# A change to a kernel

A Trainium2 kernel in Tile. Each change is traced through the code before it is run; then its result is given, and at the end why.

## The inputs

From the reference program:

~~~python
D_MODEL = 1024
BATCH = 1
SEQ = 256
DEPTH = 2
MEM_LEN = 256
CONV_CH = D_MODEL // 4
CONV_WIDTH = 31
CONV_PAD = (CONV_WIDTH - 1) // 2
DIFF_HEADS = 4
DIFF_W = D_MODEL // 2
DIFF_DV = DIFF_W // DIFF_HEADS
DIFF_DH = DIFF_DV // 2
DIFF_QK_W = DIFF_HEADS * 2 * DIFF_DH
MEM_HEADS = 4
MEM_W = D_MODEL // 4
MEM_DH = MEM_W // MEM_HEADS
MIX_W = CONV_CH + DIFF_W + MEM_W
IN_W = 2 * CONV_CH + 2 * DIFF_QK_W + DIFF_W + MEM_W
D_FF = 4 * D_MODEL
N_BUCKETS = 32
MAX_DISTANCE = 128
Q_BLOCK = 128
ALPHA = (2.0 * DEPTH) ** 0.25
BETA = (8.0 * DEPTH) ** -0.25
LN_EPS = 1e-5
DEPTH_2 = 1
CHUNK = 64
EPS = 1e-6
ATTN_HEADS = 16
HEAD_DIM = 64
Q_RANK = 256
KV_RANK = 128
IDX_HEADS = 16
IDX_DIM = 64
TOPK_MAX = 256
NUM_BUCKETS = 32
D_INNER = 2 * D_MODEL
SSD_HEADDIM = 64
SSD_HEADS = D_INNER // SSD_HEADDIM
SSD_GROUPS = 8
D_STATE = 128
CONV_W = 4
CONV_DIM = D_INNER + 2 * SSD_GROUPS * D_STATE
D_FF_2 = -(-8 * D_MODEL // (3 * 256)) * 256
IN_COLS = int(sum(IN_SIZES))
def setup_inputs(seed=0):
    out = dict(first_inputs(seed))
    for name, value in second_inputs(seed + 1).items():
        if name != "x":
            out[name + "_2"] = value
    return out
def setup_inputs(seed=0):
    import zlib
    import numpy as np
    out = dict(_drawn_inputs(seed))
    spreads = {}
    factors = {'conv_b': 7.12,
     'conv_ln_g': 8.0,
     'conv_ln_b': 8.0,
     'lambda_q1': 3.715,
     'lambda_k1': 3.048,
     'lambda_q2': 4.105,
     'lambda_k2': 4.213,
     'diff_norm_g': 8.0,
     'post_norm_mix_2': 3.797,
     'pre_norm_ffn_2': 2.833,
     'post_norm_ffn_2': 4.113,
     'q_norm_2': 5.859,
     'kv_norm_2': 8.0,
     'rel_bias_2': 4.253,
     'kidx_norm_2': 6.589,
     'conv_b_2': 8.0,
     'd_skip_2': 3.568,
     'ssd_norm_2': 4.002}
    for name, (base, spread) in spreads.items():
        noise = np.random.default_rng([zlib.crc32(name.encode()), seed]).standard_normal(out[name].shape)
        drawn = base * np.exp(spread * noise) if base else spread * noise
        out[name] = __import__('jax').numpy.asarray(drawn.astype(out[name].dtype))
    for name, factor in factors.items():
        out[name] = (out[name] * factor).astype(out[name].dtype)
    return out
~~~

## The kernel

This version passes the check below. Parts that the changes do not touch are left out, as marked.

~~~python
import math
from contextlib import ExitStack
import numpy as np
import concourse.bass as bass
import concourse.tile as tile
from concourse import mybir
from concourse.masks import make_identity
from concourse._compat import with_exitstack
import concourse._compat as _compat
def _quiet(msg, *args, **kwargs):
    pass
_compat.warn_once_per_call_stack = _quiet
_compat.log.warn_once_per_call_stack = _quiet
try:
    import concourse.bass as _b
    _b.log.warn_once_per_call_stack = _quiet
except Exception:
    pass
F32 = mybir.dt.float32
F32R = mybir.dt.float32r
BF16 = mybir.dt.bfloat16
I32 = mybir.dt.int32
AF = mybir.ActivationFunctionType
OP = mybir.AluOpType
AX = mybir.AxisListType
D = 1024
S = 256
NT = S // 128
KD = D // 128
DEPTH = 2
ALPHA = (2.0 * DEPTH) ** 0.25
LN_EPS = 1e-5
IN_W = 2304
D_FF = 4096
IN_COLS = 8688
RAW, SPLIT, CUT = 2, 4, 1024
STARTS = [0, 1, 2, 3, 4, 5, 6, 7, 8, 12, 16, 23, 32, 46, 64, 91]
def bucket_of(rel):
    n = abs(rel)
    return max(i for i in range(16) if n >= STARTS[i]) + (16 if rel > 0 else 0)
# ... lines 41 to 45 left out
    step = np.zeros((32, 4, 32), np.float32)
# ... lines 47 to 53 left out
    shp = np.zeros((128, 448), np.float32)
# ... lines 55 to 63 left out
    def cols(w, c0, n=256, k=8, k0=0):
        return w[128 * k0:128 * (k0 + k), c0:c0 + n].reshape(k, 128, n).transpose(1, 0, 2)
    def rows(w, i):
        return w[256 * i:256 * i + 256].reshape(2, 128, -1).transpose(1, 0, 2)
# ... lines 68 to 114 left out
COLS = [[("b_in", 36), ("conv_b", 4), ("diff_norm_g", 2), ("conv_b_2", 32), ("ssd_norm_2", 16), ("c_2", 8), ("q_norm_2", 2),
# ... lines 116 to 119 left out
COL_AT = {}
# ... lines 121 to 125 left out
ROWS = ["lambda_q1", "lambda_k1", "lambda_q2", "lambda_k2", "dt_bias_2", "a_log_2", "d_skip_2"]
# ... lines 127 to 129 left out
    wts = np.zeros((len(units), 128, 2048), np.float32)
# ... lines 131 to 146 left out
def unit_shapes():
    u = weight_units(lambda n, l: np.broadcast_to(np.float32(0), SHAPES[n]))
    return {k: (i, v.shape) for i, (k, v) in enumerate(u.items())}
SHAPES = {"w_mem_kv": (D, 512), "w_in": (D, IN_W), "w_out": (D, D), "w_up": (D, D_FF), "w_down": (D_FF, D),
          "w_in_2": (D, IN_COLS), "w_qidx_2": (256, 1024), "w_uq_2": (256, 2048), "w_uv_2": (16, 128, 64),
          "w_o_attn_2": (D, D), "w_o_ssd_2": (2048, D), "w_out_2": (D, D), "w_ffn_in_2": (D, 5632), "w_ffn_out_2": (2816, D)}
UNITS = unit_shapes()
def dram(ap, offset, dims):
    return bass.AP(tensor=ap.tensor, offset=ap.offset + offset, ap=dims)
class Kernel:
    def __init__(self, ctx, tc, a, out, dump=None):
        self.ctx, self.tc, self.nc, self.a, self.out = ctx, tc, tc.nc, a, out
        self.dump = dump or (lambda name, ap: None)
        self.pools = {}
        pool = self.pool(ctx)
        self.cst = pool("cst", 1)
        self.wts = pool("wts", 4)
        self.xp = pool("xp", 2)
        self.sm = pool("sm", 6)
        self.ps = pool("ps", 2, space=bass.MemoryType.PSUM)
        self.scr = pool("scr", 1, space=bass.MemoryType.DRAM)
    def pool(self, ctx):
        return lambda name, bufs, **kw: ctx.enter_context(self.tc.tile_pool(name=name, bufs=bufs, **kw))
    def ring(self, pool, **bufs):
        for tag, n in bufs.items():
            self.pools[tag] = (pool, n)
    def new(self, tag, shape, dt=F32):
        pool, n = self.pools[tag]
        return pool.tile(list(shape), dt, tag=tag, name=tag, bufs=n)
    def pair(self, tag, shape):
        return [self.new(tag, shape, F32R) for _ in range(2)]
    def small(self, n, dt=F32):
        return self.sm.tile([128, n], dt, tag=f"sm{n}", name=f"sm{n}", bufs=4 if n > 32 else 6)
    def acc(self, shape=(128, 512)):
        return self.ps.tile(list(shape), F32, tag="acc", name="acc", bufs=4)
    def mm(self, shape=(128, 2, 256)):
        return self.ps.tile(list(shape), F32, tag="mm", name="mm", bufs=2)
    def tr(self, shape=(128, 4, 128)):
        return self.ps.tile(list(shape), F32, tag="tr", name="tr", bufs=2)
    def weight(self, *key, lo_on=None, cut=CUT, parts=1):
# ... lines 187 to 190 left out
        raw = self.wts.tile([128, n], F32, tag="raw", name="raw", bufs=RAW)
# ... lines 192 to 194 left out
        hi = self.wts.tile(shape, F32R, tag="hi", name="hi", bufs=SPLIT)
        lo = self.wts.tile(shape, F32R, tag="lo", name="lo", bufs=SPLIT)
# ... lines 197 to 202 left out
    def mm3(self, out, l, r, start, stop):
        t = self.nc.tensor
        t.matmul(out=out, lhsT=l[0], rhs=r[0], start=start, stop=False)
        t.matmul(out=out, lhsT=l[0], rhs=r[1], start=False, stop=False)
        t.matmul(out=out, lhsT=l[1], rhs=r[0], start=False, stop=stop)
    def ws_unit(self, w, xT, p):
        nk = w[0].shape[1]
        for c in range(w[0].shape[-1] // 128):
            for k in range(nk):
                self.mm3(p[:, c, :], [q[:, k, 128 * c:128 * c + 128] for q in w], [q[:, k, :] for q in xT], k == 0, k == nk - 1)
    def tok_unit(self, w, xT, p, t):
        nk = w[0].shape[1]
        for k in range(nk):
            self.mm3(p, [q[:, k, 128 * t:128 * t + 128] for q in xT], [q[:, k, :] for q in w], k == 0, k == nk - 1)
    def tok_halves(self, ws, xT, p, t):
        for h in range(2):
            for k in range(4):
                self.mm3(p, [q[:, 4 * h + k, 128 * t:128 * t + 128] for q in xT], [q[:, k, :] for q in ws[h]],
                         h == 0 and k == 0, h == 1 and k == 3)
    def down(self, acc, xT, ks, w, t, first, last):
        for j, k in enumerate(ks):
            for c in range(2):
                self.mm3(acc[c], [q[:, k, 128 * t:128 * t + 128] for q in xT], [q[:, j, 512 * c:512 * c + 512] for q in w],
                         first and j == 0, last and j == len(ks) - 1)
    def rsqrt(self, v, n):
        vec = self.nc.vector
        y, t, u = self.small(n), self.small(n), self.small(n)
        self.nc.gpsimd.tensor_tensor(out=y, in0=v, in1=self.mhalf[:, 0:n], op=OP.pow)
        vec.tensor_tensor(out=t, in0=y, in1=y, op=OP.mult)
        vec.scalar_tensor_tensor(out=t, in0=t, scalar=-0.5, in1=v, op0=OP.mult, op1=OP.mult)
        vec.scalar_tensor_tensor(out=u, in0=t, scalar=1.5, in1=y, op0=OP.add, op1=OP.mult)
        return u
    def rms(self, ss, n, scale, eps):
        v = self.small(n)
        self.nc.vector.tensor_scalar(out=v, in0=ss, scalar1=scale, scalar2=eps, op0=OP.mult, op1=OP.add)
        return self.rsqrt(v, n)
    def ln_stats(self, parts, eps):
        vec = self.nc.vector
        st = self.small(6 * len(parts))
        for i, x in enumerate(parts):
            vec.bn_stats(out=st[:, 6 * i:6 * i + 6], in_=x)
        mv = self.small(2)
        vec.bn_aggr(out=mv, in_=st.rearrange("p (n s) -> p n s", n=len(parts)))
        v = self.small(1)
        vec.tensor_scalar(out=v, in0=mv[:, 1:2], scalar1=eps, scalar2=None, op0=OP.add)
        return mv, self.rsqrt(v, 1)
    def transposes(self, x, n):
        p = self.tr((128, n, 128))
        for i in range(n):
            self.nc.tensor.transpose(out=p[:, i, :], in_=x[:, i * 128:i * 128 + 128], identity=self.ident)
        return p
    def split(self, hi, lo, src):
        self.nc.scalar.activation(hi, src, AF.Copy)
        self.nc.vector.tensor_tensor(out=lo, in0=src, in1=hi.bitcast(F32), op=OP.subtract)
    def split_t(self, x, pair, k, t):
        p = self.transposes(x, 4)
        s = (slice(None), slice(k, k + 4), slice(128 * t, 128 * t + 128))
        self.split(pair[0][s], pair[1][s], p)
    def layer_norm(self, z, g, b, xT, t):
        vec = self.nc.vector
        h = [slice(0, 512), slice(512, 1024)]
        mv, r = self.ln_stats([z[:, s] for s in h], LN_EPS)
        for s in h:
            vec.scalar_tensor_tensor(out=z[:, s], in0=z[:, s], scalar=mv[:, 0:1], in1=g[:, s], op0=OP.subtract, op1=OP.mult)
        for i, s in enumerate(h):
            vec.scalar_tensor_tensor(out=z[:, s], in0=z[:, s], scalar=r, in1=b[:, s], op0=OP.mult, op1=OP.add)
            if xT is not None:
                self.split_t(z[:, s], xT, 4 * i, t)
    def row(self, ap, offset, n=D, eng=None):
        t = self.new("row", [128, n])
        (eng or self.nc.sync).dma_start(out=t, in_=dram(ap, offset, [[0, 128], [1, n]]))
        return t
    def col(self, name, i=0):
        tile_, n = COL_AT[name]
        return self.cols[:, tile_, n + i:n + i + 1]
    def constants(self):
        nc, vec, a, cst = self.nc, self.nc.vector, self.a, self.cst
        self.ident = cst.tile([128, 128], F32, name="ident")
        make_identity(nc, self.ident)
        self.mhalf = cst.tile([128, 8], F32, name="mhalf")
        nc.gpsimd.memset(self.mhalf, -0.5)
        self.shp = cst.tile([128, 448], F32, name="shp")
        self.cols = cst.tile([128, 4, 128], F32, name="cols")
    def columns(self):
        nc, vec, a, cst = self.nc, self.nc.vector, self.a, self.cst
        rows = self.new("t2", [128, 4, 128])
        nc.gpsimd.dma_start(out=rows, in_=a["cols"])
        p = self.transposes(rows.rearrange("p a b -> p (a b)"), 4)
        vec.tensor_copy(self.cols, p)
        self.scaled = cst.tile([128, 36], F32, name="scaled")
        vec.tensor_scalar(out=self.scaled, in0=self.cols[:, 0, 0:36], scalar1=0.125, scalar2=None, op0=OP.mult)
        self.dg = cst.tile([128, 2], F32, name="dg")
        brow = cst.tile([128, 96], F32, name="brow")
        nc.gpsimd.dma_start(out=brow, in_=dram(a["rows"], 512, [[0, 128], [1, 96]]))
        lam = self.new("t2", [128, 512])
        nc.gpsimd.dma_start(out=lam, in_=dram(a["rows"], 0, [[0, 128], [1, 512]]))
        nc.gpsimd.dma_start(out=self.shp, in_=a["shp"])
        self.dtb, self.al, self.dskip = brow[:, 0:32], brow[:, 32:64], brow[:, 64:96]
        pr = lam.rearrange("p (i j l d) -> p i j l d", i=2, j=2, l=2)
        e = self.small(4)
        vec.tensor_tensor(out=pr[:, :, 0], in0=pr[:, :, 0], in1=pr[:, :, 1], op=OP.mult)
        for i in range(2):
            vec.tensor_reduce(out=e[:, 2 * i:2 * i + 2], in_=pr[:, i, 0], axis=AX.X, op=OP.add)
        nc.scalar.activation(e, e, AF.Exp)
        self.nlam = cst.tile([128, 2], F32, name="nlam")
        vec.tensor_tensor(out=self.nlam, in0=e[:, 2:4], in1=e[:, 0:2], op=OP.subtract)
        for l in range(DEPTH):
            lam_init = 0.8 - 0.6 * math.exp(-0.3 * l)
            vec.tensor_scalar(out=self.nlam[:, l:l + 1], in0=self.nlam[:, l:l + 1], scalar1=-lam_init, scalar2=None, op0=OP.add)
            vec.tensor_scalar(out=self.dg[:, l:l + 1], in0=self.col("diff_norm_g", l), scalar1=1.0 - lam_init, scalar2=None, op0=OP.mult)
    def toeplitz(self):
        nc, a = self.nc, self.a
        hot = self.new("t2", [32, 512])
        nc.gpsimd.dma_start(out=hot, in_=a["hot"][:, 0:512])
        rb = self.cst.tile([32, 4], F32, name="rb")
        nc.gpsimd.dma_start(out=rb, in_=a["rel_bias"])
        p = self.mm((128, 512))
        nc.tensor.matmul(out=p[0:4, :], lhsT=rb, rhs=hot, start=True, stop=True)
        e = self.new("t2", [4, 512])
        nc.scalar.activation(e, p[0:4, :], AF.Copy)
        d = self.scr.tile([4, 512], F32, name="off")
        nc.gpsimd.dma_start(out=d, in_=e)
        rep = self.scr.tile([128, 2048], F32, name="off_rep")
        nc.gpsimd.dma_start(out=rep, in_=dram(d, 0, [[0, 128], [1, 2048]]))
        self.toep = self.b1.tile([128, 4, 384], F32, name="toep")
        nc.gpsimd.dma_start(out=self.toep, in_=dram(rep, 127, [[2047, 128], [512, 4], [1, 384]]))
    def load(self):
        nc, a = self.nc, self.a
        self.memT = self.pair("mh", [128, KD, S])
        ms = []
        for t in range(NT):
            m = self.new("s", [128, D])
            for h in range(2):
                nc.sync.dma_start(out=m[:, 512 * h:512 * h + 512], in_=a["mem"][0, t * 128:t * 128 + 128, 512 * h:512 * h + 512])
                self.split_t(m[:, 512 * h:512 * h + 512], self.memT, 4 * h, t)
            if t == 0:
                wv = self.weight("mem", 0, 1, parts=2)
        wk = self.weight("mem", 0, 0)
        self.x = []
        for t in range(NT):
            x = self.xp.tile([128, D], F32, name="x", tag="x")
            nc.sync.dma_start(out=x, in_=a["x"][0, t * 128:t * 128 + 128, :])
            self.x.append(x)
        g, b = self.row(a["emb_ln_g"], 0), self.row(a["emb_ln_b"], 0)
        self.xT = self.pair("xT", [128, KD, S])
        for t in range(NT):
            self.layer_norm(self.x[t], g, b, self.xT, t)
        self.kmT = self.b1.tile([128, 2, 2, S], F32, name="kmT")
        self.vm = self.b1.tile([128, 2, 2, 256], F32, name="vm")
        self.mem_kv(0, wk, wv)
        self.mem_kv(1, *[self.weight("mem", 1, i) for i in range(2)])
    def mem_kv(self, l, wk, wv):
        nc = self.nc
        p = self.mm()
        for t in range(NT):
            self.tok_unit(wv, self.memT, p[:, t, :], t)
        nc.scalar.activation(self.vm[:, l], p, AF.Copy)
        p = self.mm()
        self.ws_unit(wk, self.memT, p)
        nc.scalar.activation(self.kmT[:, l], p, AF.Copy)
    def conv_in(self, l):
        nc, vec, act = self.nc, self.nc.vector, self.nc.scalar
        bias = self.new("t2", [128, 512])
        nc.gpsimd.dma_start(out=bias, in_=dram(self.a["lay"], 1536 * l + 1024, [[0, 128], [1, 512]]))
        self.u = u = self.b1.tile([128, 2, 286], F32, name="u")
# ... lines 368 to 379 left out
    def chan(self, l, nm, c0, dst, bias, scale, **kw):
        for h in range(dst.shape[1] // 2):
            p = self.mm()
            self.ws_unit(self.weight(nm, l, h, **kw), self.xT, p)
            for c in range(2):
                self.nc.scalar.activation(dst[:, 2 * h + c, :], p[:, c, :], AF.Identity, bias=bias(18 * l + c0 + 2 * h + c), scale=scale)
    def values(self, l):
        nc, vec = self.nc, self.nc.vector
        ws = [self.weight("v", l, h, lo_on=nc.gpsimd) for h in range(2)]
        for t in range(NT):
            p = self.mm((128, 512))
            self.tok_halves(ws, self.xT, p, t)
            vec.tensor_tensor(out=self.v[t], in0=p, in1=self.cln[:, 512:1024], op=OP.add)
    def conv(self, l):
        vec, u = self.nc.vector, self.u
        self.cy = self.b1.tile([128, 2, 256], F32, name="cy")
        for c in range(2):
            y = self.cy[:, c, :]
            tap = lambda j: self.col("conv_w", 62 * l + 2 * j + c)
            vec.tensor_scalar(out=y, in0=u[:, c, 0:256], scalar1=tap(0), scalar2=self.col("conv_b", 2 * l + c), op0=OP.mult, op1=OP.add)
            for j in range(1, 31):
                vec.scalar_tensor_tensor(out=y, in0=u[:, c, j:j + 256], scalar=tap(j), in1=y, op0=OP.mult, op1=OP.add)
    def softmax_parts(self, s, mx, n):
        nm, sums = self.small(n), self.small(n)
        self.nc.vector.tensor_scalar(out=nm, in0=mx, scalar1=-1.0, scalar2=None, op0=OP.mult)
        for i in range(n):
            self.nc.scalar.activation(s[:, i, :], s[:, i, :], AF.Exp, bias=nm[:, i:i + 1], scale=1.0, accum_out=sums[:, i:i + 1])
        return sums
    def diff_scores(self, l, t, hp):
        nc, vec, act, pe = self.nc, self.nc.vector, self.nc.scalar, self.nc.tensor
# ... lines 410 to 427 left out
        vec.reciprocal(out=r, in_=sums)
        vec.tensor_scalar(out=c2, in0=r, scalar1=self.nlam[:, l:l + 1], scalar2=None, op0=OP.mult)
        return s, r, c2
    def diff_values(self, l, t, hp, s, r, c2):
        nc, vec, act, pe = self.nc, self.nc.vector, self.nc.scalar, self.nc.tensor
# ... lines 433 to 435 left out
        at = self.new("t2", [128, 2, 256])
# ... lines 437 to 455 left out
        vec.tensor_tensor(out=o, in0=po, in1=r[:, :, None].to_broadcast([128, 4, 128]), op=OP.mult)
        p = self.transposes(o.rearrange("p a b -> p (a b)"), 4)
        hi, lo = (q[:, 2:6, 128 * t:128 * t + 128] for q in self.mixT)
        act.activation(hi, p, AF.Identity, scale=self.dg[:, l:l + 1])
        vec.scalar_tensor_tensor(out=lo, in0=p, scalar=self.dg[:, l:l + 1], in1=hi.bitcast(F32), op0=OP.mult, op1=OP.subtract)
    def mem_attention(self, l, t):
        nc, vec, act, pe = self.nc, self.nc.vector, self.nc.scalar, self.nc.tensor
# ... lines 463 to 471 left out
        vec.tensor_scalar(out=nm, in0=mx, scalar1=-1.0, scalar2=None, op0=OP.mult)
# ... lines 473 to 476 left out
        vec.reciprocal(out=r, in_=sums)
# ... lines 478 to 489 left out
        vec.tensor_tensor(out=o.rearrange("p (i f) d -> p i f d", f=2), in0=po.rearrange("p (i f) d -> p i f d", f=2),
                          in1=rv[:, :, :, None].to_broadcast([128, 2, 2, 64]), op=OP.mult)
# ... lines 492 to 494 left out
    def conv_out(self, l, t):
        nc, vec, act, cln = self.nc, self.nc.vector, self.nc.scalar, self.cln
# ... lines 497 to 502 left out
        vec.scalar_tensor_tensor(out=z, in0=pf, scalar=mv[:, 0:1], in1=cln[:, 0:256], op0=OP.subtract, op1=OP.mult)
        vec.scalar_tensor_tensor(out=z, in0=z, scalar=r, in1=cln[:, 256:512], op0=OP.mult, op1=OP.add)
        act.activation(th, z, AF.Tanh, scale=0.5)
        vec.scalar_tensor_tensor(out=z, in0=th, scalar=1.0, in1=z, op0=OP.add, op1=OP.mult)
        p2 = self.transposes(z, 2)
        s = (slice(None), slice(0, 2), slice(128 * t, 128 * t + 128))
        hi, lo = self.mixT[0][s], self.mixT[1][s]
        act.activation(hi, p2, AF.Copy, scale=0.5)
        vec.scalar_tensor_tensor(out=lo, in0=p2, scalar=0.5, in1=hi.bitcast(F32), op0=OP.mult, op1=OP.subtract)
    def close(self, t, acc, alpha, g, b, xT):
        vec, z = self.nc.vector, self.x[t]
        for c in range(2):
            s = slice(512 * c, 512 * c + 512)
            if alpha is None:
                vec.tensor_tensor(out=z[:, s], in0=acc[c], in1=z[:, s], op=OP.add)
            else:
                vec.scalar_tensor_tensor(out=z[:, s], in0=z[:, s], scalar=alpha, in1=acc[c], op0=OP.mult, op1=OP.add)
        self.layer_norm(z, g, b, xT, t)
    def mixer_ops(self, l):
        nc, vec, gp, a = self.nc, self.nc.vector, self.nc.gpsimd, self.a
        self.cln = self.row(a["lay"], 1536 * l)
        self.v = [self.b1.tile([128, 512], F32, name="v", tag=f"v{t}") for t in range(NT)]
        self.kT = self.new("kq", [128, 4, S])
        self.qT = self.new("kq", [128, 4, S])
        self.qmT = self.b1.tile([128, 2, S], F32, name="qmT")
        self.conv_in(l)
        eighth = lambda c: self.scaled[:, c:c + 1]
        self.chan(l, "k", 8, self.kT, lambda c: self.col("b_in", c), 1.0)
        self.chan(l, "q", 4, self.qT, eighth, 0.125)
        self.mixT = self.pair("mh", [128, KD, S])
        d = [(0, 0), (0, 1), (1, 0), (1, 1)]
        st = self.diff_scores(l, 0, 0)
        self.values(l)
        for n, (t, hp) in enumerate(d):
            if n < 3:
                nxt = self.diff_scores(l, *d[n + 1])
            self.diff_values(l, t, hp, *st)
            st = nxt
            if n == 0:
                self.chan(l, "qm", 16, self.qmT, eighth, 0.125, lo_on=gp)
            if n % 2:
                self.mem_attention(l, t)
            for m in range(2):
                self.position_bias_part(8 * l + 2 * n + m)
        bo = self.row(a["b_out"], D * l)
        for t in range(NT):
            gp.tensor_scalar(out=self.x[t], in0=self.x[t], scalar1=ALPHA, scalar2=None, op0=OP.mult)
            gp.tensor_tensor(out=self.x[t], in0=self.x[t], in1=bo, op=OP.add)
        order = (1, 2, 3, 0)
        ws = [self.weight("out", l, i, lo_on=gp) for i in order[:2]]
        self.conv(l)
        ws += [self.weight("out", l, i) for i in order[2:]]
# ... lines 555 to 557 left out
    def layer(self, l):
        nc, vec, act, a = self.nc, self.nc.vector, self.nc.scalar, self.a
        order, ws = self.mixer_ops(l)
        g, b = self.row(a["ln1_g"], D * l), self.row(a["ln1_b"], D * l)
        xT = self.pair("xT", [128, KD, S])
        for t in range(NT):
            acc = [self.acc(), self.acc()]
            for n, i in enumerate(order):
                self.down(acc, self.mixT, (2 * i, 2 * i + 1), ws[n], t, n == 0, n == 3)
            self.close(t, acc, None, g, b, xT)
        self.dump(f"x1_{l}", self.x[0])
        def relu2(p, shape):
            r = self.new("t2", shape)
            act.activation(r, p, AF.Relu)
            vec.tensor_tensor(out=r, in0=r, in1=p, op=OP.mult)
            return r
        def up(j):
            h = self.new("mh", [128, 2, 4, S], F32R)
            ws = [self.weight("up", l, 2 * j + u) for u in range(2)]
            if j == 0:
                for t in range(NT):
                    p = self.mm((128, 512))
                    for u in range(2):
                        self.tok_unit(ws[u], xT, p[:, 256 * u:256 * u + 256], t)
                    self.split_t(relu2(p, [128, 512]), (h[:, 0], h[:, 1]), 0, t)
            else:
                for u in range(2):
                    p = self.mm()
                    self.ws_unit(ws[u], xT, p)
                    self.split(h[:, 0, 2 * u:2 * u + 2, :], h[:, 1, 2 * u:2 * u + 2, :], relu2(p, [128, 2, 256]))
            return h[:, 0], h[:, 1]
        acc = [[self.acc(), self.acc()] for _ in range(NT)]
        hs = [up(0)]
        for j in range(6):
# ... lines 592 to 595 left out
            for i in range(2):
                w = self.weight("down", l, 2 * j + i)
                for t in range(NT):
                    self.down(acc[t], hs[j], (2 * i, 2 * i + 1), w, t, j == 0 and i == 0, False)
        hs.append(up(7))
        g, b = self.row(a["ln2_g"], D * l), self.row(a["ln2_b"], D * l)
        self.xT = self.pair("xT", [128, KD, S]) if l + 1 < DEPTH else None
        ws = [self.weight("down", l, 12 + i) for i in range(4)]
        for t in range(NT):
            for i in range(4):
                self.down(acc[t], hs[6 + i // 2], (2 * (i % 2), 2 * (i % 2) + 1), ws[i], t, False, i == 3)
            self.close(t, acc[t], ALPHA, g, b, self.xT)
        self.dump(f"x2_{l}", self.x[0])
    def modulation_part(self, n):
        nc, vec, a = self.nc, self.nc.vector, self.a
        if n == 0:
            i, c0 = COL_AT["c_2"]
            cc = self.cols[:, i, c0:c0 + 8]
            self.sc = self.cst.tile([128, 8], F32, name="silu_c")
# ... lines 615 to 617 left out
            self.modr = self.cst.tile([128, 192], F32, name="modr")
        acc = self.new("t2", [128, 512])
        for h in range(4):
            w = self.new("s", [128, 2, 512])
            nc.sync.dma_start(out=w, in_=a["ada"][n, h])
            for k in range(2):
                s = self.sc[:, 2 * h + k:2 * h + k + 1]
                if h == 0 and k == 0:
                    vec.tensor_scalar(out=acc, in0=w[:, k, :], scalar1=s, scalar2=None, op0=OP.mult)
                else:
                    vec.scalar_tensor_tensor(out=acc, in0=w[:, k, :], scalar=s, in1=acc, op0=OP.mult, op1=OP.add)
        t = self.new("t2", [128, 512])
        vec.transpose(out=t, in_=acc)
        vec.tensor_reduce(out=self.modr[:, 16 * n:16 * n + 16], in_=t.rearrange("p (c i) -> p c i", i=32), axis=AX.X, op=OP.add)
    def modulation_end(self):
        nc, vec = self.nc, self.nc.vector
        place = self.new("t2", [128, 4, 128])
        nc.gpsimd.dma_start(out=place, in_=self.a["place"])
        p = self.tr((128, 48))
        r = self.modr.rearrange("p (c q) -> p c q", q=4)
        for q in range(4):
            nc.tensor.matmul(out=p, lhsT=place[:, q, :], rhs=r[:, :, q], start=q == 0, stop=q == 3)
        m = self.modc = self.cst.tile([128, 48], F32, name="modc")
        i, n = COL_AT["ada_b_2"]
        vec.tensor_tensor(out=m, in0=p, in1=self.cols[:, i, n:n + 48], op=OP.add)
        for c, nm, one in ((8, "pre_norm_mix_2", 1.0), (16, "post_norm_mix_2", 0.0), (32, "pre_norm_ffn_2", 1.0), (40, "post_norm_ffn_2", 0.0)):
            n = COL_AT[nm][1]
            vec.scalar_tensor_tensor(out=m[:, c:c + 8], in0=m[:, c:c + 8], scalar=one, in1=self.cols[:, i, n:n + 8], op0=OP.add, op1=OP.mult)
        p = self.tr((128, 128))
        nc.tensor.transpose(out=p[0:48, :], in_=m, identity=self.ident)
        g = self.new("t1", [48, 128])
        vec.tensor_copy(g, p[0:48, :])
        self.gates = self.scr.tile([16, 128], F32, name="gates")
        nc.gpsimd.dma_start(out=self.gates[0:8, :], in_=g[16:24, :])
        nc.gpsimd.dma_start(out=self.gates[8:16, :], in_=g[40:48, :])
    def position_bias(self):
        nc, vec, gp, a = self.nc, self.nc.vector, self.nc.gpsimd, self.a
        pos = a["positions_2"]
        one = lambda dt=F32: self.new("t1", [128, 256], dt)
        pr = one(I32)
        nc.gpsimd.dma_start(out=pr, in_=dram(pos, 0, [[0, 128], [1, 256]]))
        pc = self.b1.tile([128, 2], I32, name="pos_col")
        nc.gpsimd.dma_start(out=pc, in_=dram(pos, 0, [[1, 128], [128, 2]]))
        pe = self.b1.tile([128, 2], I32, name="pos_end")
        vec.tensor_scalar(out=pe, in0=pc, scalar1=63, scalar2=None, op0=OP.bitwise_or)
        def parts(src, mk):
            r = []
            for op, k in ((OP.arith_shift_right, 12), (OP.bitwise_and, 4095)):
                d, i = mk(F32), mk(I32)
                vec.tensor_scalar(out=i, in0=src, scalar1=k, scalar2=None, op0=op)
                vec.tensor_copy(d, i)
                r.append(d)
            return r
        rh, rl = parts(pr, one)
        ch, cl = parts(pc, lambda dt: self.small(2, dt))
        eh, el = parts(pe, lambda dt: self.small(2, dt))
        self.nadm = self.cst.tile([128, 2, 256], F32, name="nadm")
        self.reld = self.scr.tile([256, 256], BF16, name="reld")
        for t in range(NT):
            d, relb = one(), one(BF16)
            s = slice(t, t + 1)
            vec.tensor_scalar(out=d, in0=rh, scalar1=ch[:, s], scalar2=4096.0, op0=OP.subtract, op1=OP.mult)
            vec.scalar_tensor_tensor(out=d, in0=rl, scalar=cl[:, s], in1=d, op0=OP.subtract, op1=OP.add)
            vec.tensor_scalar(out=relb, in0=d, scalar1=128.0, scalar2=-128.0, op0=OP.min, op1=OP.max)
            nc.gpsimd.dma_start(out=self.reld[128 * t:128 * t + 128, :], in_=relb)
            vec.tensor_scalar(out=d, in0=rh, scalar1=eh[:, s], scalar2=4096.0, op0=OP.subtract, op1=OP.mult)
            vec.scalar_tensor_tensor(out=d, in0=rl, scalar=el[:, s], in1=d, op0=OP.subtract, op1=OP.add)
            vec.tensor_scalar(out=self.nadm[:, t, :], in0=d, scalar1=0.0, scalar2=-3.0e38, op0=OP.is_gt, op1=OP.mult)
        hs = self.new("t1", [32, 128])
        nc.gpsimd.dma_start(out=hs, in_=a["hot"][:, 512:640])
        rb = self.new("t1", [32, 16])
        nc.gpsimd.dma_start(out=rb, in_=a["rel_bias_2"])
        p = self.tr()
        nc.tensor.matmul(out=p[:, 0, 0:16], lhsT=hs, rhs=rb, start=True, stop=True)
        bd = self.new("t1", [128, 2, 64])
        for i in range(4):
            vec.tensor_scalar(out=bd[:, 0, 16 * i:16 * i + 16], in0=p[:, 0, 0:16], scalar1=self.shp[:, 384 + i:385 + i], scalar2=None, op0=OP.mult)
        vec.memset(bd[:, 1], 0.0)
        self.bd = [[self.b1.tile([128, 128], F32R, name=f"bd{g}{i}") for i in range(2)] for g in range(2)]
        for g in range(2):
            for i in range(2):
                s = slice(64 * i, 64 * i + 64)
                vec.tensor_copy(self.bd[g][0][:, s], bd[:, i ^ g, :])
                vec.tensor_tensor(out=self.bd[g][1][:, s], in0=bd[:, i ^ g, :], in1=self.bd[g][0][:, s].bitcast(F32), op=OP.subtract)
        self.bias = self.scr.tile([256, 4096], F32, name="bias2")
    def position_bias_part(self, m):
        nc, gp = self.nc, self.nc.gpsimd
        rel = self.new("rel", [128, 4, 256], BF16)
        for x in range(4):
            nc.sync.dma_start(out=rel[:, x, :], in_=dram(self.reld, 4096 * m + 1024 * x, [[256, 4], [0, 32], [1, 256]]))
        p = self.tr((128, 2, 256))
        for x in range(2):
            for g in range(2):
                st = self.new("step", [128, 256], F32R)
                gp.tensor_scalar(out=st, in0=rel[:, 2 * x + g, :], scalar1=self.shp[:, 388:389], scalar2=None, op0=OP.is_ge)
                for i in range(2):
                    nc.tensor.matmul(out=p[:, x, :], lhsT=self.bd[g][i], rhs=st, start=g == 0 and i == 0, stop=g == 1 and i == 1)
        o = self.new("t2", [128, 2, 256])
        nc.scalar.activation(o, p, AF.Copy)
        nc.sync.dma_start(out=dram(self.bias, 65536 * m, [[256, 128], [32768, 2], [1, 256]]), in_=o)
    def modulated(self, t, shift, gain, hT):
        nc, vec, act = self.nc, self.nc.vector, self.nc.scalar
        xn = self.new("s", [128, D])
        ss = self.small(1)
        act.activation(xn, self.x[t], AF.Square, accum_out=ss)
        r = self.rms(ss, 1, 1.0 / D, 1e-6)
        for h in range(2):
            hs = slice(512 * h, 512 * h + 512)
            vec.tensor_scalar(out=xn[:, hs], in0=self.x[t][:, hs], scalar1=r, scalar2=None, op0=OP.mult)
            p = self.transposes(xn[:, hs], 4)
            y = self.new("t2", [128, 4, 128])
            for k in range(4):
                kk = 4 * h + k
                vec.tensor_scalar(out=y[:, k, :], in0=p[:, k, :], scalar1=self.modc[:, gain + kk:gain + kk + 1],
                                  scalar2=self.modc[:, shift + kk:shift + kk + 1], op0=OP.mult, op1=OP.add)
            s = (slice(None), slice(4 * h, 4 * h + 4), slice(128 * t, 128 * t + 128))
            self.split(hT[0][s], hT[1][s], y)
    def first_part(self):
        nc, vec, act, gp, a = self.nc, self.nc.vector, self.nc.scalar, self.nc.gpsimd, self.a
        b2 = self.b2
        ws = [self.weight("first", h) for h in range(2)]
        self.widx = b2.tile([128, 2, 16], F32, name="widx")
        dt = b2.tile([128, 2, 32], F32, name="dt")
        self.qnT = [b2.tile([128, 2, S], F32R, name=f"qnT{i}") for i in range(2)]
        self.kvT = b2.tile([128, S], F32, name="kvT")
        self.kvTs = [b2.tile([128, S], F32R, name=f"kvTs{i}") for i in range(2)]
        self.kiT = b2.tile([128, S], F32, name="kiT")
        self.dt = dt
        return ws
    def first_matmuls(self, ws, t):
        p = self.acc((128, 496))
        self.tok_halves(ws, self.hT, p, t)
        return p
    def first_rest(self, t, p):
        nc, vec, act, dt = self.nc, self.nc.vector, self.nc.scalar, self.dt
        ss = self.small(3)
        junk = self.new("t1", [128, 256])
        for i, (c, n) in enumerate(((0, 256), (256, 128), (384, 64))):
            act.activation(junk[:, :n], p[:, c:c + n], AF.Square, scale=n ** -0.5, accum_out=ss[:, i:i + 1])
        r = self.rms(ss, 3, 1.0, 1e-6)
        z = self.new("t2", [128, 512])
        for i, (c, n) in enumerate(((0, 256), (256, 128), (384, 64))):
            vec.tensor_scalar(out=z[:, c:c + n], in0=p[:, c:c + n], scalar1=r[:, i:i + 1], scalar2=None, op0=OP.mult)
# ... lines 761 to 768 left out
        vec.tensor_scalar(out=self.kiT[:, s], in0=pt[:, 3, :], scalar1=self.col("kidx_norm_2"), scalar2=None, op0=OP.mult)
        vec.tensor_scalar(out=self.kvT[:, s], in0=pt[:, 2, :], scalar1=self.col("kv_norm_2"), scalar2=None, op0=OP.mult)
        self.split(self.kvTs[0][:, s], self.kvTs[1][:, s], self.kvT[:, s])
        vec.tensor_scalar(out=self.widx[:, t, :], in0=p[:, 448:464], scalar1=1.0 / 32, scalar2=None, op0=OP.mult)
        vec.tensor_tensor(out=dt[:, t, :], in0=p[:, 464:496], in1=self.dtb, op=OP.add)
    def steps(self):
        nc, vec, act, b2, dt = self.nc, self.nc.vector, self.nc.scalar, self.b2, self.dt
        v = dt.rearrange("p t h -> p (t h)")
        e, s1, s2, q = (self.small(64) for _ in range(4))
        act.activation(e, v, AF.Abs)
        act.activation(e, e, AF.Exp, scale=-1.0)
        vec.tensor_scalar(out=s1, in0=e, scalar1=2.0, scalar2=None, op0=OP.add)
        vec.reciprocal(out=s1, in_=s1)
        vec.tensor_tensor(out=s1, in0=s1, in1=e, op=OP.mult)
        vec.tensor_tensor(out=s2, in0=s1, in1=s1, op=OP.mult)
        vec.tensor_scalar(out=q, in0=s2, scalar1=2.0 / 17, scalar2=2.0 / 15, op0=OP.mult, op1=OP.add)
# ... lines 785 to 787 left out
        vec.tensor_tensor(out=q, in0=q, in1=s1, op=OP.mult)
        vec.scalar_tensor_tensor(out=v, in0=v, scalar=0.0, in1=q, op0=OP.max, op1=OP.add)
        act.activation(self.al, self.al, AF.Exp)
        dA = b2.tile([128, 2, 32], F32, name="dA")
        vec.scalar_tensor_tensor(out=dA, in0=dt, scalar=-1.0, in1=self.al[:, None, :].to_broadcast([128, 2, 32]), op0=OP.mult, op1=OP.mult)
        tri, ones = self.shp[:, 0:128], self.shp[:, 128:256]
        p = self.tr((128, 512))
        nc.tensor.matmul(out=p[:, 0:64], lhsT=tri, rhs=dA.rearrange("p t h -> p (t h)"), start=True, stop=True)
        nc.tensor.matmul(out=p[:, 64:96], lhsT=ones, rhs=dA[:, 0, :], start=True, stop=True)
        self.cum = b2.tile([128, 3, 32], F32, name="cum")
        vec.tensor_copy(self.cum[:, 0:2, :].rearrange("p t h -> p (t h)"), p[:, 0:64])
        vec.tensor_tensor(out=self.cum[:, 2, :], in0=self.cum[:, 0, :], in1=p[:, 64:96], op=OP.subtract)
        p = self.tr((128, 512))
        for t in range(NT):
            nc.tensor.matmul(out=p[0:32, 128 * t:128 * t + 128], lhsT=dA[:, t, :], rhs=tri, start=True, stop=True)
        cr = self.new("t1", [32, 256])
        vec.tensor_copy(cr, p[0:32, 0:256])
        self.cumd = self.scr.tile([32, 256], F32, name="cumd")
        nc.gpsimd.dma_start(out=self.cumd, in_=cr)
    def index_scores(self):
        nc, vec, act, pe = self.nc, self.nc.vector, self.nc.scalar, self.nc.tensor
        w = self.weight("qidx", 0)
        qiT = [self.new("q4", [128, 4, S]) for _ in range(2)]
# ... lines 811 to 817 left out
        self.mask = self.b2.tile([128, 2, 256], F32, name="mask")
        for t in range(NT):
            isc = self.mask[:, t, :]
            for hp in range(4):
# ... lines 822 to 827 left out
                for f in range(2):
                    rl = self.new("t2", [128, 2, 256])
                    act.activation(rl, pa[f], AF.Relu)
                    for i in range(2):
                        h = 4 * hp + 2 * i + f
                        vec.scalar_tensor_tensor(out=isc, in0=rl[:, i, :], scalar=self.widx[:, t, h:h + 1], op0=OP.mult, op1=OP.add,
                                                 in1=self.nadm[:, t, :] if hp + f + i == 0 else isc)
    def select(self, t):
        vec, isc = self.nc.vector, self.mask[:, t, :]
        for n in range(8):
            m8 = self.small(8)
            vec.max(out=m8, in_=isc)
            vec.match_replace(out=isc, in_to_replace=m8, in_values=isc, imm_value=-3.4e38)
        vec.tensor_scalar(out=isc, in0=isc, scalar1=-3.3e38, scalar2=-3.0e38, op0=OP.is_ge, op1=OP.mult)
        vec.tensor_tensor(out=isc, in0=isc, in1=self.nadm[:, t, :], op=OP.min)
    def queries(self):
# ... lines 844 to 866 left out
    def gate_unit(self, nm, i, g, part=None, **kw):
        if part != 1:
            w = self.weight(nm, i, **kw)
            p = self.mm()
            self.tok_unit(w, self.hT, p[:, 0, :], 0)
            if part == 0:
                return w, p
        else:
            w, p = kw["state"]
        self.tok_unit(w, self.hT, p[:, 1, :], 1)
        self.nc.scalar.activation(g[:, :, 256 * i:256 * i + 256], p, AF.Tanh, scale=0.5)
    def attention(self, t, hc):
        nc, vec, act, pe, gp = self.nc, self.nc.vector, self.nc.scalar, self.nc.tensor, self.nc.gpsimd
        bias = self.new("bias", [128, 4, 256])
        nc.sync.dma_start(out=bias, in_=dram(self.bias, 128 * t * 4096 + 1024 * hc, [[4096, 128], [256, 4], [1, 256]]))
        gp.tensor_tensor(out=bias, in0=bias, in1=self.mask[:, t, None, :].to_broadcast([128, 4, 256]), op=OP.add)
# ... lines 883 to 894 left out
        vec.reciprocal(out=r, in_=sums)
        py = self.mm((128, 4, 64))
# ... lines 897 to 907 left out
        vec.tensor_tensor(out=y, in0=py, in1=r[:, :, None].to_broadcast([128, 4, 64]), op=OP.mult)
# ... lines 909 to 911 left out
    def attention_out(self):
        vec = self.nc.vector
        ws = [self.weight("oattn", i) for i in range(4)]
        for t in range(NT):
            acc = [self.acc(), self.acc()]
            for i in range(4):
                self.down(acc, self.yT, (2 * i, 2 * i + 1), ws[i], t, i == 0, i == 3)
            for c in range(2):
                s = self.ga[:, t, 512 * c:512 * c + 512]
                vec.scalar_tensor_tensor(out=s, in0=s, scalar=1.0, in1=acc[c], op0=OP.add, op1=OP.mult)
    def conv4(self, p, tiles, out):
        vec, act, hw = self.nc.vector, self.nc.scalar, self.hw
        for i, c in enumerate(tiles):
            act.activation(out[:, i, :], p[:, i, :], AF.Identity, scale=hw[:, 96 + c:97 + c], bias=hw[:, 128 + c:129 + c])
            for j in (2, 1, 0):
                n = 3 - j
                vec.scalar_tensor_tensor(out=out[:, i, n:], in0=p[:, i, :256 - n], scalar=hw[:, 32 * j + c:32 * j + c + 1],
                                         in1=out[:, i, n:], op0=OP.mult, op1=OP.add)
        th = self.new("th", [128, 2, 256])
        act.activation(th, out, AF.Tanh)
        vec.scalar_tensor_tensor(out=out, in0=th, scalar=1.0, in1=out, op0=OP.add, op1=OP.mult)
    def scan_in(self, g):
        vec, act = self.nc.vector, self.nc.scalar
# ... lines 935 to 946 left out
        vec.scalar_tensor_tensor(out=zs, in0=zs, scalar=1.0, in1=p, op0=OP.add, op1=OP.mult)
        return bc, xs, zs
    def scan_group(self, g, bc, xs, zs):
        nc, vec, act, pe, gp = self.nc, self.nc.vector, self.nc.scalar, self.nc.tensor, self.nc.gpsimd
# ... lines 951 to 963 left out
        vec.tensor_tensor(out=cbm, in0=p[:, 0:384], in1=self.shp[:, 0:384], op=OP.mult)
        vec.tensor_tensor(out=m, in0=m, in1=cbm[:, None, :].to_broadcast([128, 4, 384]), op=OP.mult)
# ... lines 966 to 972 left out
        gp.tensor_tensor(out=xd, in0=xh, in1=self.dt[:, :, s4, None].to_broadcast([128, 2, 4, 64]), op=OP.mult)
# ... lines 974 to 997 left out
    def scan(self):
# ... lines 999 to 1002 left out
        for g in range(8):
# ... lines 1004 to 1006 left out
            if g:
                w = self.weight("ossd", g - 1, lo_on=gp)
                for t in range(NT):
                    self.down(acc[t], yT[g - 1], (0, 1), w, t, g == 1, False)
# ... lines 1011 to 1024 left out
    def residual(self, t, acc, g, out=False):
        nc, vec, act = self.nc, self.nc.vector, self.nc.scalar
        ss = self.small(2)
        junk = self.new("t2", [128, 512])
        for c in range(2):
            act.activation(junk, acc[c], AF.Square, accum_out=ss[:, c:c + 1])
# ... lines 1031 to 1042 left out
    def mixer(self, pool):
        nc, vec, gp, cst = self.nc, self.nc.vector, self.nc.gpsimd, self.cst
        self.hT = self.pair("hT", [128, KD, S])
        self.ssq = self.b2.tile([128, 2, 8], F32, name="ssq")
        self.hw = self.b2.tile([128, 160], F32, name="hw")
# ... lines 1048 to 1051 left out
        with ExitStack() as c2:
            p2 = self.pool(c2)("b2a", 1)
            self.ring(p2, q4=4, kvw=2, bias=2, s=2, act=2)
            self.modulated(0, 0, 8, self.hT)
            ws = self.first_part()
            pf = [self.first_matmuls(ws, 0)]
            st = [self.gate_unit("gb", i, self.gb, part=0) for i in range(2)]
            self.modulated(1, 0, 8, self.hT)
            self.first_rest(0, pf[0])
            pf.append(self.first_matmuls(ws, 1))
            self.first_rest(1, pf[1])
            for i in range(2):
                self.gate_unit("gb", i, self.gb, part=1, state=st[i])
            self.yT = self.pair("act", [128, KD, S])
            self.index_scores()
# ... lines 1067 to 1072 left out
            for n in range(8):
                self.attention(n // 4, n % 4)
                if n < 5:
                    self.gate_unit(*units[n])
            gp.tensor_scalar(out=self.gb, in0=self.gb, scalar1=1.0, scalar2=None, op0=OP.add)
            self.attention_out()
        self.dump("ya", self.ga)
        with ExitStack() as c2:
            p2 = self.pool(c2)("b2s", 1)
            self.ring(p2, bc=2, xs=2, zs=2, th=2, cr=2, m=2, cbm=1, xh=1, xd=1, y=1, yT=4, u=1)
            return self.scan()
    def second_block(self):
        nc, vec, act, a = self.nc, self.nc.vector, self.nc.scalar, self.a
        with ExitStack() as c1:
            self.b2 = self.pool(c1)("b2", 1)
            self.ring(self.b2, hT=2, g=2, t2=3, t1=2)
            mT = self.mixer(c1)
            self.dump("mT", mT[0])
            hT, g = self.mix_out(c1, mT)
        self.dump("x3", self.x[0])
    def mix_out(self, c1, mT):
        nc, vec, act, a = self.nc, self.nc.vector, self.nc.scalar, self.a
        b3 = self.pool(c1)("b3", 1)
        self.ring(b3, h2=2, t2=4, hf=6, row=1, s=2)
        g = self.row(self.gates, 0)
        hT = self.pair("h2", [128, KD, S])
        ws = [self.weight("out2", i) for i in range(4)]
        for t in range(NT):
# ... lines 1101 to 1104 left out
            self.modulated(t, 24, 32, hT)
        g = self.row(self.gates, D)
        def glu(pg, pu, shape):
            u = self.new("t2", shape)
            act.activation(u, pg, AF.Tanh, scale=0.5)
            vec.scalar_tensor_tensor(out=u, in0=u, scalar=1.0, in1=pg, op0=OP.add, op1=OP.mult)
            vec.tensor_tensor(out=u, in0=u, in1=pu, op=OP.mult)
            return u
        def up(j):
            wg, wu = self.weight("gate", j), self.weight("up2", j)
            h = self.pair("hf", [128, 2, S])
            if j == 0:
                for t in range(NT):
                    p = self.mm()
                    self.tok_unit(wg, hT, p[:, 0, :], t)
                    self.tok_unit(wu, hT, p[:, 1, :], t)
                    u = glu(p[:, 0, :], p[:, 1, :], [128, 256])
                    pt = self.transposes(u, 2)
                    s = (slice(None), slice(None), slice(128 * t, 128 * t + 128))
                    self.split(h[0][s], h[1][s], pt)
            else:
                pg, pu = self.mm(), self.mm()
                self.ws_unit(wg, hT, pg)
                self.ws_unit(wu, hT, pu)
                self.split(h[0], h[1], glu(pg, pu, [128, 2, 256]))
            return h
        acc = [[self.acc(), self.acc()] for _ in range(NT)]
        hs = [up(0)]
        for j in range(9):
            hs.append(up(j + 1))
            w = self.weight("down2", j)
            for t in range(NT):
                self.down(acc[t], hs[j], (0, 1), w, t, j == 0, False)
        hs.append(up(10))
        ws = [self.weight("down2", j) for j in (9, 10)]
        for t in range(NT):
            for i in range(2):
                self.down(acc[t], hs[9 + i], (0, 1), ws[i], t, False, i == 1)
            self.residual(t, acc[t], g, out=True)
        return hT, g
    def run(self, stop=None):
        nc, tc = self.nc, self.tc
        self.constants()
        with ExitStack() as c1:
            self.b1 = self.pool(c1)("b1", 1)
            self.ring(self.b1, mh=3, xT=2, row=2, kq=2, s=2, t2=4, t1=4, step=4, rel=1)
            self.load()
            self.columns()
            self.toeplitz()
            self.position_bias()
            for l in range(DEPTH):
                self.layer(l)
                if stop == f"layer{l}":
                    break
        if stop is None:
            self.second_block()
        else:
            for t in range(NT):
                nc.sync.dma_start(out=self.out[0, 128 * t:128 * t + 128, :], in_=self.x[t])
@with_exitstack
def tile_kernel(ctx: ExitStack, tc: tile.TileContext, a, out, dump=None, stop=None):
    Kernel(ctx, tc, a, out, dump).run(stop)
def kernel(**inputs):
    import concourse.bacc as _bacc
    import concourse.tile as _tile
    from concourse import mybir as _mybir
    from concourse.bass_utils import run_bass_kernel_spmd as _run
    nc = _bacc.Bacc("TRN2", target_bir_lowering=False, num_devices=1)
    arrays, args = {}, {}
    for name, value in pack(inputs).items():
        v = np.ascontiguousarray(value)
        arrays[f"in_{name}"] = v
        args[name] = nc.dram_tensor(f"in_{name}", v.shape, _mybir.dt.from_np(v.dtype), kind="ExternalInput").ap()
    out = nc.dram_tensor("out_0", (1, S, D), F32, kind="ExternalOutput").ap()
    with _tile.TileContext(nc) as tc:
        tile_kernel(tc, args, out)
    r = _run(nc, [arrays], core_ids=[0])
    return r.results[0]["out_0"]
~~~

## The check

Each version is built for the chip and then run in the instruction-level simulator with its race detector on. The run must end, and the outputs must be finite and agree with the reference within bounds. A version can fail by a data race, a semaphore race, a deadlock, NaN or inf, wrong values, a read of memory that it has not written, or a refusal by the build. The simulator fills memory that was never written with NaN and refuses most reads of bytes that still belong to an earlier tile. Tile gives a tile its slot at its first write; tiles of one tag take their slots in the order in which the code first writes them, while other ready work may be reordered; a deadlock over slots is found when the kernel is built. The race detector takes semaphore waits and drains, with what follows from them, as order. Queue order serves between TensorE's matmuls and transposes, except in the row-tile case below; on another engine it does not order a compute instruction's write after an earlier compute instruction's read, whatever the distance. It also counts as data races, when nothing orders them, two engines on one PSUM bank and 32-partition quadrant, reads included; two matmuls from different row tiles of one tiling mode into one bank and quadrant; and two Pool instructions in which different Q7 cores both read or both write the same 16 partitions, the cores being counted from each operand's start partition. A wait on an engine's compute instruction covers its earlier compute instructions. Most reads of SBUF or PSUM bytes last written under another tensor's name are refused, padding included.

## Change 1, to the kernel above

~~~diff
--- before.py
+++ after.py
@@ -701,18 +701,18 @@
                 vec.tensor_tensor(out=self.bd[g][1][:, s], in0=bd[:, i ^ g, :], in1=self.bd[g][0][:, s].bitcast(F32), op=OP.subtract)
         self.bias = self.scr.tile([256, 4096], F32, name="bias2")
     def position_bias_part(self, m):
-        nc, gp = self.nc, self.nc.gpsimd
+        nc, vec = self.nc, self.nc.vector
         rel = self.new("rel", [128, 4, 256], BF16)
         for x in range(4):
             nc.sync.dma_start(out=rel[:, x, :], in_=dram(self.reld, 4096 * m + 1024 * x, [[256, 4], [0, 32], [1, 256]]))
+        st = self.new("step", [128, 4, 256], F32R)
+        vec.tensor_scalar(out=st, in0=rel, scalar1=self.shp[:, 388:389], scalar2=None, op0=OP.is_ge)
         p = self.tr((128, 2, 256))
         for x in range(2):
             for g in range(2):
-                st = self.new("step", [128, 256], F32R)
-                gp.tensor_scalar(out=st, in0=rel[:, 2 * x + g, :], scalar1=self.shp[:, 388:389], scalar2=None, op0=OP.is_ge)
                 for i in range(2):
-                    nc.tensor.matmul(out=p[:, x, :], lhsT=self.bd[g][i], rhs=st, start=g == 0 and i == 0, stop=g == 1 and i == 1)
-        o = self.new("t2", [128, 2, 256])
+                    nc.tensor.matmul(out=p[:, x, :], lhsT=self.bd[g][i], rhs=st[:, 2 * x + g, :], start=g == 0 and i == 0, stop=g == 1 and i == 1)
+        o = self.new("bo", [128, 2, 256])
         nc.scalar.activation(o, p, AF.Copy)
         nc.sync.dma_start(out=dram(self.bias, 65536 * m, [[256, 128], [32768, 2], [1, 256]]), in_=o)
     def modulated(self, t, shift, gain, hT):
@@ -1147,7 +1147,7 @@
         self.constants()
         with ExitStack() as c1:
             self.b1 = self.pool(c1)("b1", 1)
-            self.ring(self.b1, mh=3, xT=2, row=2, kq=2, s=2, t2=4, t1=4, step=4, rel=1)
+            self.ring(self.b1, mh=3, xT=2, row=2, kq=2, s=2, t2=4, t1=3, step=1, rel=1, bo=1)
             self.load()
             self.columns()
             self.toeplitz()
~~~

### Trace

1. The diff, hunk by hunk.
   - `position_bias_part`: the handle changes from `gp` to `vec`. Four `step` tiles [128,256] F32R become one [128,4,256], and four Pool `is_ge` operations become one VectorE operation on `rel`.
   - The matmuls read `st[:, 2 * x + g, :]`. The output tile `o` moves from tag `t2` to a new tag `bo`.
   - `run`: ring `b1` gets `t1=3` (was 4), `step=1` (was 4) and `bo=1`.

2. Indices of the fused compare. For x=0,g=0 the matmul reads slice 0; for x=0,g=1 slice 1; for x=1,g=1 slice 3. The old code read `rel[:, 2 * x + g, :]`, the same numbers. The `rel` tile is fully written by the four DMAs x=0..3 before use. The values match.

3. Operand legality. VectorE reads bf16 `rel` and a [128,1] fp32 scalar from `shp` column 388, all in SBUF, and writes F32R in SBUF. The Trainium skill says a VectorE pointer scalar is read at its own dtype, so bf16 data beside an fp32 scalar is fine. Both operands start at partition 0. The shape [128,4,256] agrees on both sides.

4. Does `step=1` or `bo=1` jam? Trip m=0 writes `st`, eight matmuls read it, and it is released. Trip m=1 waits for those reads, which need only `bd` and `p`. `bo` is written by ScalarE, read by one DMA, then released. Neither tile is held across another of its own tag, in trip 0, 7 or 15. Both close.

5. Is every `bo` and `step` user in `b1`'s ring scope? `position_bias_part` is called in `mixer_ops`, inside the `with` that calls `self.ring(self.b1, ...)`. The names exist.

6. Space, in bytes per partition. `step` stays at 4096, `bo` adds 2048, and `t1` drops 1024, so growth is 1024. Readable parts of `b1`: mh 24576, xT 16384, row, kq, s and t2 8192 each, t1 3072, step 4096, rel 2048, bo 2048, toep 6144, kmT and vm 8192, u 2304, cy 2048, v 4096, qmT 2048, bd 2048, pos 64, giving 111936. With weights at most 81920 (2 raw and 8 split tiles of 8192), xp 8192, constants about 8064 and small tiles about 2560, the sum is 212672 against about 208 KiB. It is tight, and the total is not exact because `weight`, `conv_in` and others are partly left out. Overflow stays possible but unshown.

7. Who uses `t1` in the first block? `position_bias` does, through `one`. First writes run: `pr` (DMA), then in `parts(pr, one)` the integer tile `i` for the shift, `d` = `rh`, the second `i`, then `d` = `rl`.
   - With three slots: `pr` A, `i` B, `rh` C.
   - The second `i` needs a slot; the first `i` was last read by the copy to `rh`, so B is free.
   - `pr` is last read by the second `i`, so A is free for `rl`. After the copy, B is free.
   - Held: `rl` A, `rh` C.
   This part runs with three slots.

8. Loop trip t=0. `vec.tensor_scalar(out=d, in0=rh, ...)` first writes `d`, taking B. All three slots are held. Next comes `vec.tensor_scalar(out=relb, in0=d, scalar1=128.0, ...)`, the first write of `relb`, also tag `t1`. Which slot can come free before it?
   - `rh` is read again by the second `out=d, in0=rh, scalar1=eh[:, s]` and in trip t=1.
   - `rl` is read again by the same pair.
   - `d` is rewritten by that pair and read last by the `nadm` line, all after `relb` reads it.
   The second write of `d` must follow the read of `d` by the `relb` instruction, a write after a read. So `d` cannot be released until `relb` is written, and `relb` cannot be written until a slot is released.

9. Could reordering escape? Trip t=1's reads of `rh` and `rl` sit behind its own `d`, which needs a `t1` slot in turn and is first written after `relb`. The dtype does not matter: `one(BF16)` still uses tag `t1`. No order frees a slot. With four slots `relb` took the fourth, so the old count was the minimum.

10. Later `t1` users in `position_bias` (`hs`, `rb`, `bd`) come after the loop; `hs` and `rb` are released after one matmul, and three slots would serve them.

11. Weighing. The slot cycle over `t1` at `relb` in trip 0 is certain on every schedule and is found when the kernel is built. The space margin is a lesser possibility. The fused compare and the `bo` tag are sound. The forecast is a deadlock over `t1` slots.

Verdict before the run: it deadlocks (chance of passing: 3 in 100).

### Result

The version deadlocked.

~~~text
DeadlockException: Deadlock detected!
Tile u_3571 (needed by I-3572, InstMemset from kernel.py::368) is waiting for a slot of tag 'u' (without tag= or offset=, a tile's tag is its name) of pool 'b1' (bufs=1); all of that tag's slots are held by u_554.
Tile t1_503 (needed by I-506, InstTensorScalarPtr from kernel.py::681) is waiting for a slot of tag 't1' (without tag= or offset=, a tile's tag is its name) of pool 'b1' (bufs=3); all of that tag's slots are held by t1_476, t1_480, t1_502.
Tile row_1665 (needed by I-1666, InstDMACopy from kernel.py::273) is waiting for a slot of tag 'row' (without tag= or offset=, a tile's tag is its name) of pool 'b1' (bufs=2); all of that tag's slots are held by row_1663, row_545.
Tile hi_1603 (needed by I-1605, InstActivation from kernel.py::200) is waiting for a slot of tag 'hi' (without tag= or offset=, a tile's tag is its name) of pool 'wts' (bufs=4); all of that tag's slots are held by hi_1059, hi_1516, hi_1524, hi_1595.
Tile raw_1850 (needed by I-1851, InstDMACopy from kernel.py::194) is waiting for a slot of tag 'raw' (without tag= or offset=, a tile's tag is its name) of pool 'wts' (bufs=2); all of that tag's slots are held by raw_1601, raw_1842.
If the tiles on a line above must be live at the same time, raise bufs= for their tag or give some of them another tag.
  line 1179, in kernel: with _tile.TileContext(nc) as tc:
~~~

## Trying a fix

Steps 8 and 9 found it. `t1_503` is `relb` of trip 0, first written by I-506; its three slots, cut by `t1=3`, are held by t1_476 (`rh`), t1_480 (`rl`) and t1_502 (`d`). `relb` needs a slot outside `t1`; `rel` is idle there and large enough.

~~~diff
--- before.py
+++ after.py
@@ -675,5 +675,5 @@
         self.reld = self.scr.tile([256, 256], BF16, name="reld")
         for t in range(NT):
-            d, relb = one(), one(BF16)
+            d, relb = one(), self.new("rel", [128, 256], BF16)
             s = slice(t, t + 1)
             vec.tensor_scalar(out=d, in0=rh, scalar1=ch[:, s], scalar2=4096.0, op0=OP.subtract, op1=OP.mult)
~~~

Only `rh`, `rl` and one `d` then live in `t1` through the loop. `relb` takes 512 bytes of the 2048-byte `rel` slot and frees it after its store, so trip 1 and later `position_bias_part` follow, and no space is added. The tight total of step 6 stays, and left-out `t1` users in the attention and convolution code may need a fourth slot, which is the main risk. Chance of passing: 77 in 100.

The patched version passed the check.

The run confirms that the build now orders every instruction and that three `t1` slots and the space suffice, left-out users included; the patched version was not run on a chip. The patch cures the fault and keeps the whole change. `relb` of trip 1 waits for trip 0's store to `self.reld`, as it did with four `t1` slots, where `rh`, `rl` and the `d` of trip 1 held the other three. What the patch adds is that the first `rel` tile of `position_bias_part` waits for its slot until trip 1's store is done. Restoring `t1=4` would also break the cycle, but would bring step 6's estimate to 213696, above about 208 KiB.

## Why change 1 failed

The rule that decides the case comes from the check's text: a tile takes its slot at its first write, and tiles of one tag are first written in code order. The build deadlocks when every slot of a tag holds a tile with a remaining use that waits for the next first write of that tag, directly or through other instructions and the order of first writes. A use that only stands later in the code, and does not wait for that write, may be moved ahead and free its slot. Before the change, `t1=4` supplied the slot that `relb` needed.

On a chip. The build stops while the instructions are being ordered, so no program exists and nothing reaches a chip.

The trace in hindsight. Step 8 decided it: `rh`, `rl` and `d` live, and `relb` asking for a fourth slot. Step 7's slot order up to the loop holds, and step 9 rightly rules out reordering.

Step 6 recounts to 111936 for `b1` and 212672 in all, against about 208 KiB; growth is 2048 less 1024, so 1024. It rested partly on left-out lines. Its open doubt, overflow, is settled by the patched version, which keeps the same ring counts, adds no tag and builds. That pass also bears out steps 2 to 5 on the fused compare and on `step=1` and `bo=1`.

To carry over. When a change lowers a tag's buffer count, look at every user of the tag, including functions the diff leaves alone, and count, at each first write, the tiles whose remaining uses cannot all come before it; tiles made before a loop and read in its last trip are a common case.
